# Transformer layer: windowed attention, gated recurrence, cross-attention and feed-forward network

A Trainium2 kernel in raw Bass for eight cores, and a series of changes to it. Each change is traced through the code, then its result is given.

`Prog` records every instruction with the keys it reads and writes, and from those keys it derives which operations an instruction must wait for; semaphores carry the waits between engines and DMAs. Weights stream through a ring of `NW` = 7 `wbuf` slots that `wslot` hands out in call order. For the twelve attention units, `weave` interleaves the projections of `att_dense` on the PE with the timed steps of normalisation (`nstep`) and of the previous unit's `att_side`. Input tiles pass through the `xst` buffers, are normalised into `hnA`, and are transposed into `hT`, or into `mnT` for the two memory tiles that `kv_dense` turns into `kcT` and `vc`. The recurrent heads, the merge, the cross-attention and the feed-forward stage follow, and they reuse the bytes of `R`.

## The inputs

The reference program's inputs, by name, type and shape, before any split over the cores:

~~~text
x: float32 [4, 2048, 2048]
mem: float32 [4, 256, 2048]
ln_mix_w: float32 [1, 2048]
w_in: float32 [1, 2048, 12800]
hg_norm_w: float32 [1, 128]
hg_lower_bounds: float32 [2, 1024]
w_branch_a: float32 [1, 512, 2048]
w_branch_b: float32 [1, 1024, 2048]
w_out: float32 [1, 2048, 2048]
ln_cross_w: float32 [1, 2048]
ln_mem_w: float32 [1, 2048]
wq_cross: float32 [1, 2048, 512]
wkv_cross: float32 [1, 2048, 1024]
wo_cross: float32 [1, 512, 2048]
ln_ffn_w: float32 [1, 2048]
w1: float32 [1, 2048, 5632]
w3: float32 [1, 2048, 5632]
w2: float32 [1, 5632, 2048]
ln_final_w: float32 [2048]
~~~

## The kernel

This version passes the check below. Parts that the changes do not touch are left out, as marked.

~~~python
import numpy as np
from contextlib import ExitStack
import concourse.bass as bass
import concourse.mybir as mybir
from concourse.bass_utils import run_bass_kernel_spmd
F32 = mybir.dt.float32
BF16 = mybir.dt.bfloat16
AF = mybir.ActivationFunctionType
ALU = mybir.AluOpType
ENGS = ("pe", "act", "dve", "pool", "sp")
D = 2048
T = 1024
EPS = 1e-6
NW = 7
SCALE = 128.0 ** -0.5
class Op:
    __slots__ = ("eng", "fn", "dma", "idx", "eidx", "deps", "seq", "dsem", "dval", "has_dep")
    def __init__(self, eng, fn, dma):
        self.eng = eng
        self.fn = fn
        self.dma = dma
        self.deps = []
        self.seq = None
        self.dsem = None
        self.dval = None
        self.has_dep = False
def flat(keys):
    out = []
    for k in keys:
        if isinstance(k, list):
            out.extend(k)
        else:
            out.append(k)
    return out
class Prog:
    N_DMA_SEMS = 40
    def __init__(self, nc):
        self.nc = nc
        self.ops = []
        self.last_w = {}
        self.readers = {}
        self.ecount = {e: 0 for e in ENGS}
    def op(self, eng, fn, reads=(), writes=(), dma=False):
        reads = flat(reads)
        writes = flat(writes)
        xk = [k for k in reads if isinstance(k, tuple) and k[0] in ("ps", "tb")]
        if xk:
            reads = [k for k in reads if k not in xk]
            writes = list(writes) + [k for k in xk if k not in writes]
        o = Op(eng, fn, dma)
        o.idx = len(self.ops)
        o.eidx = self.ecount[eng]
        self.ecount[eng] += 1
        deps = {}
        for k in reads:
            w = self.last_w.get(k)
            if w is not None:
                deps[w.idx] = (w, "raw")
        for k in writes:
            w = self.last_w.get(k)
            if w is not None and w.idx not in deps:
                deps[w.idx] = (w, "self" if k[0] == "cfj" else "waw")
            rd = self.readers.get(k)
            if rd:
                for r in rd.values():
                    if r.idx not in deps and r is not o:
                        deps[r.idx] = (r, "war")
        for k in reads:
# ... lines 69 to 73 left out
        for p, kind in deps.values():
            if (not p.dma) and p.eng == eng and not dma:
                if kind == "self" or (kind == "raw" and eng != "pe" and p.eidx >= o.eidx - 2):
                    o.deps.append(p)
                    p.has_dep = True
# ... lines 79 to 83 left out
    def pe(self, fn, reads=(), writes=()):
        return self.op("pe", fn, reads, writes)
    def act(self, fn, reads=(), writes=()):
        return self.op("act", fn, reads, writes)
    def dve(self, fn, reads=(), writes=()):
        return self.op("dve", fn, reads, writes)
    def pool(self, fn, reads=(), writes=()):
        return self.op("pool", fn, reads, writes)
    def dma(self, q, fn, reads=(), writes=()):
        return self.op(q, fn, reads, writes, dma=True)
    def emit(self, stack):
        nc = self.nc
        esem = {e: stack.enter_context(nc.semaphore("s_" + e)) for e in ENGS}
        dsems = [stack.enter_context(nc.semaphore("d%d" % i)) for i in range(self.N_DMA_SEMS)]
        cnt = {e: 0 for e in ENGS}
        dtot = [0] * self.N_DMA_SEMS
        NSW = 24
        nxt = {"sw": 0, "hw": 0}
        for o in self.ops:
            if o.dma:
# ... lines 104 to 111 left out
                o.dval = dtot[d]
            elif o.has_dep:
                cnt[o.eng] += 1
                o.seq = cnt[o.eng]
# ... lines 116 to 121 left out
        def run(ename, eng):
            waited_e = {e: 0 for e in ENGS}
            waited_d = [0] * self.N_DMA_SEMS
            for o in by_eng[ename]:
                need_e = {}
                need_d = {}
                for p in o.deps:
                    if p.dma:
                        need_d[p.dsem] = max(need_d.get(p.dsem, 0), p.dval)
                    else:
                        need_e[p.eng] = max(need_e.get(p.eng, 0), p.seq)
                if o.dma and o.dval > 16:
                    need_d[o.dsem] = max(need_d.get(o.dsem, 0), o.dval - 16)
                for e, v in need_e.items():
# ... lines 136 to 143 left out
                if o.dma:
                    ins.then_inc(dsems[o.dsem], 16)
                elif o.seq is not None:
                    ins.then_inc(esem[ename], 1)
            if ename == "sp":
# ... lines 149 to 156 left out
def sl(start, n, step=1):
    return slice(start, start + (n - 1) * step + 1, step)
def build():
    nc = bass.Bass("TRN2", target_bir_lowering=False)
    def din(name, shape):
        return nc.dram_tensor(name, shape, F32, kind="ExternalInput").ap()
# ... lines 163 to 180 left out
    y = nc.dram_tensor("y", [T, D], F32, kind="ExternalOutput").ap()
    def kview(w):
        return w.rearrange("(kc p) n -> p kc n", p=128)
    w_in_v = kview(w_in)
    with ExitStack() as st:
        P = Prog(nc)
        def sb(name, shape, dt):
            return st.enter_context(nc.sbuf_tensor(name, shape, dt))
        def ps(name, shape, dt):
            return st.enter_context(nc.psum_tensor(name, shape, dt))
        hT = sb("hT", [128, 2, 16, 1024], BF16)
        R = sb("R", [128, 16384], F32)
# ... lines 193 to 209 left out
        PB = [ps("P%d" % i, [128, 512], F32) for i in range(8)]
        Hprev = hT[:, 0].rearrange("p a b -> p (a b)")
        xs = R[:].rearrange("p (t d) -> p t d", t=8)
        def Rb(a, b):
            return R[:, a:b].bitcast(BF16)
        P.dma("sp", lambda e: e.dma_start(out=cf[:], in_=cst), writes=["cf"])
# ... lines 216 to 219 left out
        MBLK = cb[:, 128:256]
        ones = cb[:, 256:384]
        MSK = cb[:, 384:896]
# ... lines 223 to 228 left out
        P.act(lambda e: e.activation(out=hgl[:, 0:8], in_=hgl[:, 0:8], func=AF.Exp), reads=["hgl"], writes=["hgl"])
        P.dve(lambda e: e.tensor_scalar(out=hgl[:, 0:8], in0=hgl[:, 0:8], scalar1=1.0, scalar2=None, op0=ALU.add),
              reads=["hgl"], writes=["hgl"])
        P.dve(lambda e: e.reciprocal(out=hgl[:, 0:8], in_=hgl[:, 0:8]), reads=["hgl"], writes=["hgl"])
# ... lines 233 to 239 left out
        def wslot():
            k = ring[0] % NW
            ring[0] += 1
            return k
        def wdma(k, dst, src):
            P.dma("pool", lambda e: e.dma_start(out=dst, in_=src), writes=[("w", k)])
        def wload(src, a, b):
            k = wslot()
            dst = wbuf[k][:, 0:a * b].rearrange("p (a b) -> p a b", a=a)
            wdma(k, dst, src)
            return dst, ("w", k)
        pre = {}
        def prefetch(name, fn):
            if name not in pre:
                pre[name] = fn()
        def take(name, fn):
            if name not in pre:
                pre[name] = fn()
            return pre.pop(name)
        def mm(out, lhsT, rhs, start, stop, reads, writes, skip=False):
            P.pe(lambda e: e.matmul(out, lhsT, rhs, start=start, stop=stop, skip_group_check=skip), reads=reads, writes=writes)
        evc = [0]
        def evac(out, in_, reads, writes, eng=None):
            if eng is None:
                eng = "act" if evc[0] % 2 == 0 else "dve"
                evc[0] += 1
            if eng == "act":
                P.act(lambda e: e.copy(out=out, in_=in_), reads=reads, writes=writes)
            elif eng == "dve":
                P.dve(lambda e: e.tensor_copy(out=out, in_=in_), reads=reads, writes=writes)
            else:
                P.pool(lambda e: e.tensor_copy(out=out, in_=in_), reads=reads, writes=writes)
        def hkeys(w0, w1_):
            return [("h", t) for t in range(w0 // 128, (w1_ - 1) // 128 + 1)]
        def hw(kc, w0, n, step=1):
            half = w0 // 1024
            c0 = w0 % 1024
            if step == 1:
                return hT[:, half, kc, c0:c0 + n]
            return hT[:, half, kc, sl(c0, n, step)]
        o_attT = Rb(14336, 16384).rearrange("p (h n) -> p h n", h=4)
        acc = R[:, 12288:14336].rearrange("p (a n) -> p a n", a=2)
        mnT = Rb(10240, 12288).rearrange("p (a b) -> p a b", a=16)
        row0 = R[:, 3584:5632]
        xst = [R[:, 8192:10240], R[:, 10240:12288], R[:, 12288:14336], R[:, 14336:16384]]
        XK = [("xst", 0), ("xst", 1), "acc", "o_attT"]
        hnA = [(Rb(2560, 3584), ["hn0"]), (tmp4[:, 1024:2048].bitcast(BF16), [("tmpf", 2), ("tmpf", 3)])]
        XT = [8, 9, 10, 11, 12, 13, 14, 15, 7, 6, 5, 4, 3, 2, 1, 0, 16, 17]
        XS = [0, 1, 2, 3, 0, 1, 2, 3, 0, 1, 0, 1, 0, 1, 0, 1, 0, 0]
        def row_load(i):
            P.dma("sp", lambda e: e.dma_start(out=row0, in_=lnw[i:i + 1, :].broadcast_to([128, D])), writes=["row0"])
        def xin(i):
            t = XT[i]
            src = xp[t * 128:(t + 1) * 128, :] if t < 8 else (
                xo[(t - 8) * 128:(t - 7) * 128, :] if t < 16 else memb[(t - 16) * 128:(t - 15) * 128, :])
            P.dma("sp", lambda e: e.dma_start(out=xst[XS[i]], in_=src), writes=[XK[XS[i]]])
        def xnorm(i):
            k = XK[XS[i]]
            xi = xst[XS[i]]
            hn, hk = hnA[i % 2]
            c = rsv[:, i:i + 1]
            P.act(lambda e: e.activation(out=hn, in_=xi, func=AF.Square, accum_out=c), reads=[k], writes=hk + [("rs", i)])
            P.act(lambda e: e.activation(out=c, in_=c, func=AF.Ln, scale=1.0 / D, bias=epsc[:, 0:1]),
                  reads=[("rs", i), "epsc"], writes=[("rs", i)])
            P.act(lambda e: e.activation(out=c, in_=c, func=AF.Exp, scale=-0.5), reads=[("rs", i)], writes=[("rs", i)])
            P.dve(lambda e: e.scalar_tensor_tensor(out=hn, in0=xi, scalar=c, in1=row0, op0=ALU.mult, op1=ALU.mult),
                  reads=[k, ("rs", i), "row0"], writes=hk)
        def xtr(i):
            t = XT[i]
            hn, hk = hnA[i % 2]
            for g in range(2):
                b = 4 + g
                tb = PB[b][:, :].bitcast(BF16)
                for j in range(8):
                    kc = g * 8 + j
                    P.pe(lambda e, tb=tb, j=j, kc=kc: e.transpose(out=tb[:, j * 128:(j + 1) * 128],
                                                                  in_=hn[:, kc * 128:(kc + 1) * 128], identity=ident),
                         reads=hk + ["cb"], writes=[("ps", b)])
                if t < 16:
                    dst, dk = hT[:, t // 8, g * 8:(g + 1) * 8, (t % 8) * 128:(t % 8 + 1) * 128], ("h", t)
                else:
                    dst, dk = mnT[:, g * 8:(g + 1) * 8, (t - 16) * 128:(t - 15) * 128], ("xst", 1)
                evac(dst, tb.rearrange("p (a b) -> p a b", a=8), [("ps", b)], [dk], eng=("act", "dve")[g])
        banks = [[0, 1], 0]
        def use_banks(*b):
            banks[0] = list(b)
            banks[1] = 0
        def nbank():
            b = banks[0][banks[1] % len(banks[0])]
            banks[1] += 1
            return b
        MM512 = 0.22
        wkv_v = kview(wkv_c)
        def kv_dense(W):
            for hh in range(4):
                w, wk = W[hh // 2]
                b = nbank()
                for kc in range(16):
                    mm(PB[b][:, 0:256], w[:, kc, (hh % 2) * 128:(hh % 2 + 1) * 128], mnT[:, kc, :], kc == 0, kc == 15,
                       [wk, ("xst", 1)], [("ps", b)])
                evac(kcT[:, hh, :], PB[b][:, 0:256], [("ps", b)], ["kcT"])
                yield 8 * MM512
            for vb in range(2):
                w, wk = W[2 + vb]
                for mt in range(2):
                    b = nbank()
                    for kc in range(16):
                        mm(PB[b][:, 0:256], mnT[:, kc, mt * 128:(mt + 1) * 128], w[:, kc, :], kc == 0, kc == 15,
                           [wk, ("xst", 1)], [("ps", b)])
                    evac(vc[:, mt, vb * 256:(vb + 1) * 256], PB[b][:, 0:256], [("ps", b)], ["vc"])
                    yield 8 * MM512
        def att_load(hh, g):
            k = wslot()
            qk = wbuf[k][:, :].rearrange("p (kc t c) -> p kc t c", kc=16, t=2)
            qcol = g * 512 + hh * 128
            kcol = 1536 + g * 512 + hh * 128
            vcol = 3072 + g * 512 + hh * 128
            wdma(k, qk[:, :, 0, :], w_in_v[:, :, qcol:qcol + 128])
            wdma(k, qk[:, :, 1, :], w_in_v[:, :, kcol:kcol + 128])
            wv_, wvk = wload(w_in_v[:, :, vcol:vcol + 128], 16, 128)
            return qk, ("w", k), wv_, wvk
        HG_COL = {"f": 5632, "i": 6656, "q": 4608, "g": 7680}
        def hg_load(hp, nm):
            c0 = HG_COL[nm] + hp * 256
            return wload(w_in_v[:, :, c0:c0 + 256], 16, 256)
        def mg_load(cp):
            k = wslot()
            wab = wbuf[k]
            wa = wab[:, 0:1024].rearrange("p (a b) -> p a b", a=4)
            wb = wab[:, 1024:3072].rearrange("p (a b) -> p a b", a=8)
            wdma(k, wa, kview(w_ba)[:, :, cp * 256:(cp + 1) * 256])
            wdma(k, wb, kview(w_bb)[:, :, cp * 256:(cp + 1) * 256])
            ga, gak = wload(w_in_v[:, :, 8704 + cp * 256:8704 + (cp + 1) * 256], 16, 256)
            gb, gbk = wload(w_in_v[:, :, 10752 + cp * 256:10752 + (cp + 1) * 256], 16, 256)
            return wa, wb, ("w", k), ga, gak, gb, gbk
        AB = (0, 5632)
        def abuf(u):
            o = AB[u % 2]
            return Rb(o, o + 512), Rb(o + 512, o + 1536), Rb(o + 1536, o + 2560).rearrange("p (t d) -> p t d", d=128)
        def akey(u, n):
            return ("at" + n, u % 2)
        def att_dense(u, W):
# ... lines 382 to 384 left out
            rr = (1, 4, 8)[g]
            def proj(t, w0, dst, key):
                b = nbank()
                n = min(512, 2048 - w0) if g > 0 or w0 >= 1024 else 128
                for kc in range(16):
                    mm(PB[b][:, 0:n], qk[:, kc, t, :], hw(kc, w0, n), kc == 0, kc == 15, [kq] + hkeys(w0, w0 + n), [("ps", b)])
                    if kc % 4 == 3 and kc < 15:
                        yield 4 * MM512 * n / 512
                if rr == 1:
                    evac(dst, PB[b][:, 0:n], [("ps", b), "Rfree2"], [key])
                else:
                    evac(dst, PB[b][:, :].rearrange("p (m r) -> p r m", r=rr), [("ps", b), "Rfree2"], [key])
                yield 4 * MM512 * n / 512
            def kdst(w0):
                if g == 0:
                    c0 = w0 - 896
                    return k[:, c0:c0 + (512 if w0 >= 1024 else 128)]
                if g == 1:
                    n = (w0 - 512) // 512
                    return k[:, n * 512:(n + 1) * 512].rearrange("p (r m) -> p r m", r=4)
                half, sg = divmod(w0 // 512, 2)
                return k[:, half * 1024:(half + 1) * 1024].rearrange("p (r m) -> p r m", r=8)[:, :, sg * 64:(sg + 1) * 64]
            def vtiles(i0, lst):
                b = nbank()
                for i, (w0, step) in enumerate(lst):
                    hi = min(w0 + 128 * step, (w0 // 1024 + 1) * 1024)
                    for kc in range(16):
                        mm(PB[b][:, i * 128:(i + 1) * 128], hw(kc, w0, 128, step), wv_[:, kc, :], kc == 0, kc == 15,
                           [wvk] + hkeys(w0, hi), [("ps", b)])
                    if i < len(lst) - 1:
                        yield 4 * MM512
                n = len(lst)
                evac(V[:, i0:i0 + n, :], PB[b][:, 0:n * 128].rearrange("p (a b) -> p a b", a=n), [("ps", b), "Rfree2"],
                     [akey(u, "V")])
                yield 4 * MM512
            for th in range(2):
# ... lines 421 to 425 left out
                if g == 0:
                    yield from vtiles(1 + 4 * th, [(1024 + 128 * (4 * th + i), 1) for i in range(4)])
                elif g == 1:
                    yield from vtiles(4 + 4 * th, [(1024 + 512 * th + r, 4) for r in range(4)])
            if g == 2:
                for th in range(2):
                    yield from vtiles(8 + 4 * th, [(1024 + 4 * th + r, 8) for r in range(4)])
            if g == 0:
                yield from proj(1, 896, kdst(896), akey(u, "k"))
                yield from vtiles(0, [(896, 1)])
            elif g == 1:
                yield from proj(1, 512, kdst(512), akey(u, "k"))
                yield from vtiles(0, [(512 + r, 4) for r in range(4)])
# ... lines 439 to 443 left out
        def blocks(g, b):
            if g == 0:
                return [(2 * b, 2 * b), (2 * b + 1, 2 * b), (2 * b + 1, 2 * b + 1), (2 * b + 2, 2 * b + 1)]
            if g == 1:
                return [(b, 2 * b), (4 + b, 2 * b), (4 + b, 2 * b + 1), (8 + b, 2 * b + 1)]
            return [(2 * b, 2 * b), (8 + 2 * b, 2 * b), (2 * b + 1, 2 * b + 1), (8 + 2 * b + 1, 2 * b + 1)]
        def att_side(u):
# ... lines 451 to 453 left out
            def score(b):
                sb_ = 2 + b % 2
                E = tmp4[:, b * 256:(b + 1) * 256].bitcast(BF16)
# ... lines 457 to 461 left out
                if g == 2:
                    E2 = E.rearrange("p (a n) -> p a n", a=2)
                    M = MSK2.rearrange("p (a n) -> p a n", a=1).broadcast_to([128, 2, 256])
                elif g == 1 or b == 0:
                    E2, M = E, MSK
                else:
                    E2 = E.rearrange("p (a n) -> p a n", a=2)
                    M = MSK[:, 256:512].rearrange("p (a n) -> p a n", a=1).broadcast_to([128, 2, 256])
                P.dve(lambda e: e.tensor_tensor(out=E2, in0=E2, in1=M, op=ALU.mult), reads=[ek, "cb"], writes=[ek])
            def pv(b):
                pb_ = 6 + b % 2
                E = tmp4[:, b * 256:(b + 1) * 256].bitcast(BF16)
# ... lines 474 to 483 left out
                if g == 0:
                    dst = acc[:, :, b * 256:(b + 1) * 256]
                    P.dve(lambda e: e.tensor_copy(out=dst, in_=sv), reads=[("ps", pb_)], writes=["acc"])
                    return
                if g == 1:
                    dst = acc.rearrange("p a (m r) -> p a r m", r=4)[:, :, b, :]
                else:
                    dst = acc.rearrange("p a (m r) -> p a r m", r=8)[:, :, 2 * b:2 * b + 2, :]
                    sv = PB[pb_][:, :].rearrange("p (a r m) -> p a r m", a=2, r=2)
                P.dve(lambda e: e.tensor_tensor(out=dst, in0=dst, in1=sv, op=ALU.add), reads=[("ps", pb_), "acc"], writes=["acc"])
            score(0)
            yield
            score(1)
            yield
            pv(0)
            score(2)
            yield
            pv(1)
            score(3)
            yield
            pv(2)
            yield
            pv(3)
            if g == 2:
                P.act(lambda e: e.activation(out=acc[:, 1, :], in_=acc[:, 1, :], func=AF.Ln), reads=["acc"], writes=["acc"])
                P.act(lambda e: e.activation(out=acc[:, 1, :], in_=acc[:, 1, :], func=AF.Exp, scale=-1.0), reads=["acc"],
                      writes=["acc"])
                P.dve(lambda e: e.tensor_tensor(out=o_attT[:, hh, :], in0=acc[:, 0, :], in1=acc[:, 1, :], op=ALU.mult),
                      reads=["acc"], writes=["o_attT"])
            yield
        def weave(dense, side, at):
            acc_ = 0.0
            ev = sorted([(t, 0, side) for t in at], key=lambda x: x[0]) if not isinstance(side, list) else sorted(side, key=lambda x: x[0])
            n = 0
            while n < len(ev) and ev[n][0] <= 0:
                next(ev[n][2], None)
                n += 1
            for c in dense:
                acc_ += c
                while n < len(ev) and acc_ >= ev[n][0]:
                    next(ev[n][2], None)
                    n += 1
            while n < len(ev):
                next(ev[n][2], None)
                n += 1
            if not isinstance(side, list):
                for _ in side:
                    pass
        def steps(fns):
            for f in fns:
                f()
                yield
        row_load(0)
        for i in range(4):
            xin(i)
        W = att_load(0, 0)
        for i in range(4):
            xnorm(i)
            if i > 0:
                xtr(i - 1)
            if i + 4 < 9:
                xin(i + 4)
        use_banks(0, 1, 6, 7)
        def nstep(i):
            def f():
                if i + 1 < 16:
                    xnorm(i + 1)
                xtr(i)
                j = i + 5 if i < 5 else i + 3
                if (i < 5 or i >= 7) and j < 16:
                    xin(j)
            return f
        NST = {0: [(0.0, 3), (2.5, 4), (5.0, 5), (7.5, 6), (10.0, 7), (15.0, 8)],
               1: [(1.0, 9), (5.0, 10), (9.0, 11), (13.0, 12), (17.0, 13)], 2: [(1.0, 14), (6.0, 15)]}
        ATT_D = (22.5, 28.2, 35.2)
        prev = None
        for u in range(12):
            hh, g = divmod(u, 3)
            if u > 0:
                W = take(("att", u), lambda: att_load(*divmod(u, 3)))
            if u == 5:
                KW = [wload(wkv_v[:, :, i * 256:(i + 1) * 256], 16, 256) for i in range(4)]
            if u < 11 and u != 5:
                prefetch(("att", u + 1), lambda: att_load(*divmod(u + 1, 3)))
            elif u == 11:
                for nm in ("f", "i", "q"):
                    prefetch(("hg", 0, nm), lambda nm=nm: hg_load(0, nm))
            ev = []
            if u in NST:
                ns = steps([nstep(i) for _, i in NST[u]])
                ev += [(t, 0, ns) for t, _ in NST[u]]
            if u == 5:
                ms = steps([lambda: (row_load(2), xin(16)), lambda: xnorm(16), lambda: (xin(17), xtr(16)), lambda: xnorm(17),
                            lambda: xtr(17)])
                ev += [(t, 2, ms) for t in (1.0, 8.0, 12.0, 19.0, 23.0)]
            if prev is not None:
                use_banks(0, 1)
                D_ = ATT_D[g]
                ev += [(D_ * f, 1, prev) for f in (0.06, 0.2, 0.36, 0.52, 0.68, 0.84)]
            weave(att_dense(u, W), ev, None)
            if u == 5:
                prefetch(("att", 6), lambda: att_load(2, 0))
                for _ in kv_dense(KW):
                    pass
            prev = att_side(u)
        o_hgT = Rb(10240, 14336).rearrange("p (h n) -> p h n", h=8)
        BSZ = 2304
        BB0 = 3072
        P.dve(lambda e: e.memset(dummy[:, 1:2], 0.0),
              writes=[("atq", 0), ("atk", 0), ("atV", 0), "hn0", "row0", "Rfree2"])
        hgd = [0]
        def hbank():
            i = hgd[0] % 2
            hgd[0] += 1
            return i
        BA, BT, BKV = 3, 4, (5, 6)
        BOS = (7, 2)
        TT = PB[BT][:, :].bitcast(BF16)
        def slot(u):
            base = BB0 + (u % 3) * BSZ
            f = lambda a, n: R[:, base + a:base + a + n]
            b = lambda a, n: Rb(base + a, base + a + n)
            d = dict(s=u % 3)
            if u % 3 == 0:
                d["A"], d["B"], d["K"] = R[:, 0:1024], R[:, 1024:2048], R[:, 2048:3072]
                d["kl"], d["klT"], d["v"] = b(0, 512), b(512, 512), b(1024, 512)
            else:
                a0 = 512 * (u % 3 - 1)
                d["A"] = R[:, a0:a0 + 512]
                for i, n in enumerate(("B", "C", "K", "QS")):
                    d[n] = R[:, (i + 2) * 512:(i + 3) * 512]
                d["GS"] = f(0, 512)
# ... lines 616 to 620 left out
        def hg_key(u):
            F = lambda *i: [("hgf", k) for k in i]
            G = lambda *i: [("hgb", u % 3, k) for k in i]
            if u % 3 == 0:
                t = {"A": F(0, 1), "B": F(2, 3), "K": F(4, 5), "kl": G(0, 1), "klT": G(2, 3), "v": G(4, 5)}
            else:
                t = {"A": F(u % 3 - 1), "B": F(2), "C": F(3), "K": F(4), "QS": F(5), "GS": G(0, 1), "qe": G(2), "ke": G(3),
                     "keT": G(4), "v": G(5), "aT": G(6), "T": G(7, 8), "r": G(2, 3), "on": G(7, 8)}
            return lambda n: t[n]
        def hg_dense(u, W):
# ... lines 631 to 634 left out
            K = hg_key(u)
            (fw, fk), (iw, ik), (qw, qk_), (gw, gk) = W
            c1 = hgc[:, 8 + h:9 + h]
            def proj(w, wk, half, th, dst, key, fn, scale, span=0):
                b = hbank()
                hk = hkeys(half * 1024 + th * 512, half * 1024 + th * 512 + 512)
                for kc in range(16):
                    mm(PB[b][:, :], w[:, kc, j * 128:(j + 1) * 128], hT[:, half, kc, th * 512:(th + 1) * 512],
                       kc == 0, kc == 15, [wk] + hk, [("ps", b)])
                    if kc % 4 == 3 and kc < 15:
                        yield 4 * MM512
                P.act(lambda e: e.activation(out=dst, in_=PB[b][:, :], func=fn, scale=scale),
                      reads=[("ps", b), "Rfree2"], writes=[K(key)])
                yield 4 * MM512
            def vproj(half, t0, n):
                for g in range(n // 4):
                    b = hbank()
                    for i in range(4):
# ... lines 653 to 658 left out
                        if g * 4 + i + 1 == n - 2:
                            hg_ew2(u)
                    dst = d["v"][:, g * 512:(g + 1) * 512]
                    evac(dst, PB[b][:, :], [("ps", b), "Rfree2"], [K("v")], eng="act" if g == 0 else "dve")
                    yield 4 * MM512
            if kind == 0:
# ... lines 665 to 675 left out
        def hg_ew(u):
# ... lines 677 to 679 left out
            K = hg_key(u)
# ... lines 681 to 710 left out
        def hg_ew2(u):
            h, kind = divmod(u, 3)
            d = slot(u)
            K = hg_key(u)
# ... lines 715 to 728 left out
        def hg_side(u):
# ... lines 730 to 732 left out
            K = hg_key(u)
            U = hU[h % 2]
# ... lines 735 to 753 left out
            BO = BOS[u % 2]
# ... lines 755 to 772 left out
            for c in range(8):
                i, bk = c // 2, BKV[c % 2]
                P.dve(lambda e, c=c: e.tensor_scalar(out=d["T"][:, c, :], in0=U[:], scalar1=gv[:, c:c + 1], scalar2=None,
                                                     op0=ALU.mult), reads=[uk, ("hgv", u % 2)], writes=[K("T")])
                P.dve(lambda e, c=c, i=i, bk=bk: e.scalar_tensor_tensor(
# ... lines 778 to 792 left out
        def hg_rms(u):
            h, kind = divmod(u, 3)
            if u < 0 or kind == 0:
                return
            th = kind - 1
            d = slot(u)
            K = hg_key(u)
            BO = BOS[u % 2]
# ... lines 801 to 810 left out
        NU = 24
        HG_AT = {0: (5.0, 6.6, 12.0, 13.4), 1: (3.0, 4.5, 6.0), 2: (5.0, 6.6, 12.0, 13.4)}
        Wp = None
        for u in range(NU):
            h, kind = divmod(u, 3)
            hp = h // 2
            if u % 6 == 0:
                Wp = [take(("hg", hp, nm), lambda nm=nm: hg_load(hp, nm)) for nm in ("f", "i", "q", "g")]
                if hp < 3:
                    for nm in ("f", "i", "q"):
                        prefetch(("hg", hp + 1, nm), lambda nm=nm: hg_load(hp + 1, nm))
                else:
                    prefetch(("mg", 0), lambda: mg_load(0))
            if u == 0:
                weave(hg_dense(u, Wp), att_prev, (0.5, 1.3, 2.6, 3.5, 6.1, 7.9))
                P.dve(lambda e: e.memset(dummy[:, 2:3], 0.0),
                      writes=[("atq", 1), ("atk", 1), ("atV", 1), "acc", ("xst", 0), ("xst", 1), "Rfree2"] +
                      [("E", b) for b in range(4)] + [("tmpf", i) for i in range(4)])
            else:
# ... lines 830 to 832 left out
        HB = lambda s: [("hgb", s, i) for i in range(9)]
        XOLD = {0: [("hgf", i) for i in range(4)], 1: [("hgf", 4), ("hgf", 5)] + HB(0), 2: HB(0) + HB(1), 3: HB(1) + HB(2),
                4: HB(2), 5: [("oh", h, th) for h in range(4) for th in range(2)],
                6: [("oh", h, th) for h in range(4, 8) for th in range(2)], 7: ["o_attT"]}
        def x_load(t):
            P.dma("sp", lambda e: e.dma_start(out=xs[:, t, :], in_=xo[t * 128:(t + 1) * 128, :]),
                  writes=[("x", t, i) for i in range(4)] + XOLD[t])
        def load_row(i):
            k = wslot()
            dst = wbuf[k][:, :].bitcast(F32)
            P.dma("sp", lambda e: e.dma_start(out=dst, in_=lnw[i:i + 1, :].broadcast_to([128, D])), writes=[("w", k)])
            return dst, ("w", k)
        w_out_v = kview(w_out)
        def wout_load(nb, kh):
            return wload(w_out_v[:, kh * 8:(kh + 1) * 8, nb * 512:(nb + 1) * 512], 8, 512)
        def mg_gates(c, th, W):
            wa, wb, kab, ga, gak, gb, gbk = W
# ... lines 850 to 852 left out
            for i, (gw, gk) in enumerate(((ga, gak), (gb, gbk))):
                b = nbank()
                for kc in range(16):
                    mm(PB[b][:, :], gw[:, kc, (c % 2) * 128:(c % 2 + 1) * 128], hT[:, 1, kc, tsl], kc == 0, kc == 15,
                       [gk] + hk, [("ps", b)])
                    if kc % 4 == 3 and kc < 15:
                        yield 4 * MM512
                f = 2 * par + i
# ... lines 861 to 863 left out
        def mg_out(c, th, W):
# ... lines 865 to 867 left out
            m = []
            for i, (w, n, src, sk) in enumerate(((wa, 4, o_attT, lambda kc: "o_attT"), (wb, 8, o_hgT, lambda kc: ("oh", kc, th)))):
                b = nbank()
                for kc in range(n):
# ... lines 872 to 881 left out
        for cp in range(8):
            W = take(("mg", cp), lambda: mg_load(cp))
            if cp < 7:
                prefetch(("mg", cp + 1), lambda: mg_load(cp + 1))
            else:
                for nb in range(2):
                    for kh in range(2):
                        prefetch(("wout", nb, kh), lambda nb=nb, kh=kh: wout_load(nb, kh))
            if cp == 0:
                use_banks(0, 1)
                def first():
                    for th in range(2):
                        yield from mg_gates(0, th, W)
# ... lines 895 to 902 left out
            for c in (2 * cp, 2 * cp + 1):
                if c == 0:
                    continue
                for th in range(2):
                    for _ in mg_gates(c, th, W):
                        pass
                    mg_out(c, th, W)
        for t in (5, 6, 7, 0):
            x_load(t)
        def add_x(b, t, nb):
            P.dve(lambda e: e.tensor_tensor(out=xs[:, t, nb * 512:(nb + 1) * 512], in0=xs[:, t, nb * 512:(nb + 1) * 512],
                                            in1=PB[b][:, :], op=ALU.add), reads=[("ps", b), ("x", t, nb)], writes=[("x", t, nb)])
        sqc = [0]
        def sq_x(t, nb):
            z = sqc[0] % 4
            sqc[0] += 1
            P.act(lambda e: e.activation(out=cf[:, z * 256:(z + 1) * 256].bitcast(BF16), in_=xs[:, t, nb * 512:(nb + 1) * 512], func=AF.Square,
                                         accum_out=ssv[:, t * 4 + nb:t * 4 + nb + 1]),
                  reads=[("x", t, nb)], writes=["cf", ("cfj", z), ("ss", t)])
        def rstd_x(t):
            s4 = t * 4
            P.dve(lambda e: e.tensor_tensor(out=ssv[:, s4:s4 + 2], in0=ssv[:, s4:s4 + 2], in1=ssv[:, s4 + 2:s4 + 4], op=ALU.add),
                  reads=[("ss", t)], writes=[("ss", t)])
            P.dve(lambda e: e.tensor_tensor(out=rsv[:, t:t + 1], in0=ssv[:, s4:s4 + 1], in1=ssv[:, s4 + 1:s4 + 2], op=ALU.add),
                  reads=[("ss", t)], writes=[("rs", t)])
            P.act(lambda e: e.activation(out=rsv[:, t:t + 1], in_=rsv[:, t:t + 1], func=AF.Ln, scale=1.0 / D, bias=epsc[:, 0:1]),
                  reads=[("rs", t), "epsc"], writes=[("rs", t)])
            P.act(lambda e: e.activation(out=rsv[:, t:t + 1], in_=rsv[:, t:t + 1], func=AF.Exp, scale=-0.5),
                  reads=[("rs", t)], writes=[("rs", t)])
        def scale_x(t, out, row, rk, wkeys, c0=0, n=D):
            P.dve(lambda e: e.scalar_tensor_tensor(out=out, in0=xs[:, t, c0:c0 + n], scalar=rsv[:, t:t + 1], in1=row[:, c0:c0 + n],
                                                   op0=ALU.mult, op1=ALU.mult),
                  reads=[("x", t, i) for i in range(c0 // 512, (c0 + n) // 512)] + [("rs", t), rk], writes=wkeys)
        def transpose_x(t, hn, hk):
            for g in range(2):
                b = 6 + g
                tb = PB[b][:, :].bitcast(BF16)
                for j in range(8):
                    kc = g * 8 + j
                    P.pe(lambda e, tb=tb, j=j, kc=kc: e.transpose(out=tb[:, j * 128:(j + 1) * 128],
                                                                  in_=hn[:, kc * 128:(kc + 1) * 128], identity=ident),
                         reads=[hk, "cb"], writes=[("ps", b)])
                evac(hT[:, 1, g * 8:(g + 1) * 8, t * 128:(t + 1) * 128], tb.rearrange("p (a b) -> p a b", a=8),
                     [("ps", b)], [("h", 8 + t)], eng="act")
# ... lines 947 to 949 left out
        hnA2 = [(tmp4[:, i * 1024:(i + 1) * 1024].bitcast(BF16), [("tmpf", 2 * i), ("tmpf", 2 * i + 1)]) for i in range(2)]
        row1 = None
        for nb in range(4):
            wh = [take(("wout", nb, kh), lambda: None) for kh in range(2)]
            if nb == 0:
                for kh in range(2):
                    prefetch(("wout", 2, kh), lambda: wout_load(2, kh))
                row1 = load_row(1)
            elif nb == 1:
                for kh in range(2):
                    prefetch(("wout", 3, kh), lambda: wout_load(3, kh))
            elif nb == 2:
                for i in range(2):
                    prefetch(("wq", i), lambda: wload(wq_v[:, :, i * 256:(i + 1) * 256], 16, 256))
            else:
                for i in range(2):
                    prefetch(("wo", i), lambda: wload(wo_v[:, :, i * 1024:(i + 1) * 1024], 4, 1024))
            order = (1, 2, 3, 4, 5, 6, 7, 0) if nb == 0 else range(8)
            for t in order:
                b = nbank()
                for kc in range(16):
                    w, wk = wh[kc // 8]
                    mm(PB[b][:, :], hT[:, 0, kc, t * 128:(t + 1) * 128], w[:, kc % 8, :], kc == 0, kc == 15,
                       [wk, ("mT", kc)], [("ps", b)])
                add_x(b, t, nb)
                sq_x(t, nb)
                if nb == 3 and t > 0:
                    rstd_x(t - 1)
                    scale_x(t - 1, hnA2[(t - 1) % 2][0], row1[0], row1[1], hnA2[(t - 1) % 2][1])
# ... lines 979 to 985 left out
        ocT = bufY.rearrange("p (h n) -> p h n", h=4)
        wq = [take(("wq", i), lambda: None) for i in range(2)]
        wo2 = [take(("wo", i), lambda: None) for i in range(2)]
        row3 = load_row(3)
        def q_proj(hh, th):
            w, wk = wq[hh // 2]
            j = hh % 2
            b = nbank()
            for kc in range(16):
                mm(PB[b][:, :], w[:, kc, j * 128:(j + 1) * 128], hT[:, 1, kc, th * 512:(th + 1) * 512],
                   kc == 0, kc == 15, [wk] + hkeys(1024 + th * 512, 1536 + th * 512), [("ps", b)])
            evac(qcT[:, hh, th * 512:(th + 1) * 512], PB[b][:, :], [("ps", b)], [("qc", hh, th), ("mT", 8 + hh)],
                 eng="dve" if th == 0 else "act")
        ecr = [tmpf[i].bitcast(BF16).rearrange("p (m n) -> p m n", m=2) for i in range(2)]
        def c_score(hh, th, sbk):
            par = hh % 2
            for mt in range(2):
                b = sbk[mt]
                mm(PB[b][:, :], kcT[:, hh, mt * 128:(mt + 1) * 128], qcT[:, hh, th * 512:(th + 1) * 512], True, True,
                   ["kcT", ("qc", hh, th)], [("ps", b)])
                P.act(lambda e, b=b, mt=mt: e.activation(out=ecr[par][:, mt, :], in_=PB[b][:, :], func=AF.Exp, scale=SCALE),
                      reads=[("ps", b)], writes=[("tmpf", par)])
# ... lines 1008 to 1041 left out
        def wo_piece(t, n2):
            w, wk = wo2[n2 // 2]
            b = nbank()
            for kc in range(4):
                mm(PB[b][:, :], ocT[:, kc, t * 128:(t + 1) * 128], w[:, kc, (n2 % 2) * 512:(n2 % 2 + 1) * 512], kc == 0, kc == 3,
                   [wk, ("oc", kc, t // 4)], [("ps", b)])
            add_x(b, t, n2)
            sq_x(t, n2)
        def hn_scale(t):
            ap, k, old = hnB[t % 4]
            scale_x(t, ap, row3[0], row3[1], [k] + old)
        def hn_tr(t):
            transpose_x(t, hnB[t % 4][0], hnB[t % 4][1])
        def wo_tile(t):
            for n2 in range(4):
                wo_piece(t, n2)
                if n2 == 1 and t > 0:
                    rstd_x(t - 1)
            if t > 0:
                hn_scale(t - 1)
# ... lines 1062 to 1076 left out
        UOLD = [[("qc", hh, th) for hh in (0, 1) for th in range(2)], [("qc", hh, th) for hh in (2, 3) for th in range(2)],
                [("oc", hh, th) for hh in (0, 1) for th in range(2)], [("oc", hh, th) for hh in (2, 3) for th in range(2)]]
        w1_v, w3_v, w2_v = kview(w1), kview(w3), kview(w2)
        NFB = 22
        sic = [0]
        def ffn_load(fb):
            return wload(w1_v[:, :, fb * 256:(fb + 1) * 256], 16, 256) + wload(w3_v[:, :, fb * 256:(fb + 1) * 256], 16, 256)
# ... lines 1084 to 1098 left out
        def w2_load(fb):
            return wload(w2_v[:, fb * 2:(fb + 1) * 2, :], 2, 2048)
        def ffn_down(fbs, ws, t, nb):
            b = nbank()
            n = 0
            for (w2b, w2k), fb in zip(ws, fbs):
                for j in range(2):
                    mm(PB[b][:, :], uT[fb % 4][:, j, t * 128:(t + 1) * 128], w2b[:, j, nb * 512:(nb + 1) * 512], n == 0,
                       n == 2 * len(fbs) - 1, [w2k, ("uT", fb % 4, t // 4)], [("ps", b)])
                    n += 1
            add_x(b, t, nb)
# ... lines 1110 to 1125 left out
        for fp in range(NFB // 2 - 2):
            for fb in (2 * fp + 2, 2 * fp + 3):
                W = ffn_load(fb)
# ... lines 1129 to 1136 left out
        for fb in (NFB - 2, NFB - 1):
            W = ffn_load(fb)
# ... lines 1139 to 1146 left out
        def store(t, c0, n):
            ks = [("x", t, i) for i in range(c0 // 512, (c0 + n) // 512)]
            scale_x(t, xs[:, t, c0:c0 + n], rowf, "rowf", ks, c0, n)
            P.dma("sp", lambda e: e.dma_start(out=y[t * 128:(t + 1) * 128, c0:c0 + n], in_=xs[:, t, c0:c0 + n]),
                  reads=ks, writes=[("y", t, c0)])
# ... lines 1152 to 1184 left out
_NC_CACHE = {}
# ... lines 1186 to 1216 left out
def kernel(**inputs):
    if "nc" not in _NC_CACHE:
        _NC_CACHE["nc"] = build()
    nc = _NC_CACHE["nc"]
    in_maps = _prep_inputs(inputs)
    res = run_bass_kernel_spmd(nc, in_maps, core_ids=list(range(8)))
    out = np.zeros((4, 2048, D), np.float32)
    for c in range(8):
        b, h = c // 2, c % 2
        out[b, h * T:(h + 1) * T] = res.results[c]["y"]
    return out
~~~

## The check

Each version is built for the chip and then run in the instruction-level simulator with its race detector on. The run must end, and the outputs must be finite and agree with the reference within bounds. A version can fail by a data race (a PSUM bank conflict among them), a semaphore race, a deadlock, NaN or inf, wrong values, a read of memory that it has not written, or a refusal by the build. The simulator fills memory that was never written with NaN and refuses most reads of bytes that still belong to an earlier tile.

## Change 1, to the kernel above

~~~diff
--- before.py
+++ after.py
@@ -554,7 +554,7 @@
                     xin(j)
             return f
         NST = {0: [(0.0, 3), (2.5, 4), (5.0, 5), (7.5, 6), (10.0, 7), (15.0, 8)],
-               1: [(1.0, 9), (5.0, 10), (9.0, 11), (13.0, 12), (17.0, 13)], 2: [(1.0, 14), (6.0, 15)]}
+               1: [(1.0, 9), (5.0, 10), (9.0, 11), (13.0, 12), (17.0, 13)], 2: [(1.0, 14), (6.0, 15), (13.0, 16), (20.0, 17)]}
         ATT_D = (22.5, 28.2, 35.2)
         prev = None
         for u in range(12):
~~~

The change adds two timed steps, `nstep(16)` and `nstep(17)`, to the `NST[2]` schedule of the third attention unit. Two things are to be checked: whether the `mnT` data that `kv_dense` reads comes only from the `u == 5` calls of `xtr(16)` and `xtr(17)`, and whether the added `xtr` calls write `R[:, 10240:12288]` only after `xnorm(15)` has read `xst[1]`.

`kv_dense(KW)` is called under `if u == 5:`, after `weave` has run every remaining event of that unit. Among those events the `ms` steps call `xtr(16)`, which writes `mnT` columns 0 to 127, and `xtr(17)`, columns 128 to 255, each in two groups of eight kc. All 16 × 256 positions are therefore rewritten. The steps added to unit 2 transpose what `hnA[0]` and `hnA[1]` hold then, the rows of `xnorm(14)` and `xnorm(15)`. That data is written memory, and the later pass replaces it under the same key `("xst", 1)`.

The four `NST[2]` steps share one generator `ns`, so they run as 14, 15, 16, 17. `nstep(14)` records `xnorm(15)`, which reads `xst[1]` under `("xst", 1)`. `nstep(16)` and `nstep(17)` skip `xnorm`, since `i + 1 < 16` is false, and load nothing, since `j` is 19 or 20. Their evacuations write `("xst", 1)`: the first takes a "war" edge to those reads, and each later one takes a "waw" edge to the one before it. `XS[16]` and `XS[17]` are 0, so no later `xin` writes these bytes.

Verdict: it passes the check.

Result: the version passed the check.

## Change 2, to the kernel above

~~~diff
--- before.py
+++ after.py
@@ -550,7 +550,7 @@
                     xnorm(i + 1)
                 xtr(i)
                 j = i + 5 if i < 5 else i + 3
-                if (i < 5 or i >= 7) and j < 16:
+                if (i < 5 or i >= 7) and j < 18:
                     xin(j)
             return f
         NST = {0: [(0.0, 3), (2.5, 4), (5.0, 5), (7.5, 6), (10.0, 7), (15.0, 8)],
~~~

The change raises the bound in `nstep` so that `xin(16)` and `xin(17)` are also issued during units 1 and 2. Two things are to be checked: whether the added loads into `xst[0]` come after `xnorm(14)` has read that buffer and touch no other live bytes, and whether `xnorm(16)` and `xnorm(17)` at `u == 5` each read the tile loaded for them.

For i of 5 and above `nstep` sets `j = i + 3`. The new bound lets i = 13, a step of `NST[1]`, call `xin(16)`, and i = 14, in `NST[2]`, call `xin(17)`; i = 15 gives 18 and stops. `XS[16]` and `XS[17]` are both 0, so both loads write `xst[0]`, `R[:, 8192:10240]`. Its last earlier load is `xin(14)`, and `nstep(13)` records `xnorm(14)` ahead of `xin(16)`, so the key `("xst", 0)` gives a "war" edge; `xin(17)` then follows `xin(16)` by "waw". The odd `abuf` ends at 5632 + 2560 = 8192 and `xst[1]` begins at 10240, so no other buffer is touched.

The test `i + 1 < 16` is unchanged, so nothing normalises the early loads. At u = 5 the first `ms` step calls `row_load(2)` and `xin(16)` again, which makes tile 16 the last write of `("xst", 0)` when `xnorm(16)` reads it. `xin(17)` is recorded after that read and waits for it, and `xnorm(17)` comes next. Each normalisation reads its own tile.

Verdict: it passes the check.

Result: the version passed the check.

## Change 3, on top of change 2

~~~diff
--- before.py
+++ after.py
@@ -318,7 +318,7 @@
                 if t < 16:
                     dst, dk = hT[:, t // 8, g * 8:(g + 1) * 8, (t % 8) * 128:(t % 8 + 1) * 128], ("h", t)
                 else:
-                    dst, dk = mnT[:, g * 8:(g + 1) * 8, (t - 16) * 128:(t - 15) * 128], ("xst", 1)
+                    dst, dk = mnT[:, g * 8:(g + 1) * 8, (t - 16) * 128:(t - 15) * 128], "o_attT"
                 evac(dst, tb.rearrange("p (a b) -> p a b", a=8), [("ps", b)], [dk], eng=("act", "dve")[g])
         banks = [[0, 1], 0]
         def use_banks(*b):
@@ -336,7 +336,7 @@
                 b = nbank()
                 for kc in range(16):
                     mm(PB[b][:, 0:256], w[:, kc, (hh % 2) * 128:(hh % 2 + 1) * 128], mnT[:, kc, :], kc == 0, kc == 15,
-                       [wk, ("xst", 1)], [("ps", b)])
+                       [wk, "o_attT"], [("ps", b)])
                 evac(kcT[:, hh, :], PB[b][:, 0:256], [("ps", b)], ["kcT"])
                 yield 8 * MM512
             for vb in range(2):
@@ -345,7 +345,7 @@
                     b = nbank()
                     for kc in range(16):
                         mm(PB[b][:, 0:256], mnT[:, kc, mt * 128:(mt + 1) * 128], w[:, kc, :], kc == 0, kc == 15,
-                           [wk, ("xst", 1)], [("ps", b)])
+                           [wk, "o_attT"], [("ps", b)])
                     evac(vc[:, mt, vb * 256:(vb + 1) * 256], PB[b][:, 0:256], [("ps", b)], ["vc"])
                     yield 8 * MM512
         def att_load(hh, g):
@@ -546,7 +546,9 @@
         use_banks(0, 1, 6, 7)
         def nstep(i):
             def f():
-                if i + 1 < 16:
+                if i + 1 < 18:
+                    if XT[i + 1] == 16:
+                        row_load(2)
                     xnorm(i + 1)
                 xtr(i)
                 j = i + 5 if i < 5 else i + 3
@@ -554,7 +556,7 @@
                     xin(j)
             return f
         NST = {0: [(0.0, 3), (2.5, 4), (5.0, 5), (7.5, 6), (10.0, 7), (15.0, 8)],
-               1: [(1.0, 9), (5.0, 10), (9.0, 11), (13.0, 12), (17.0, 13)], 2: [(1.0, 14), (6.0, 15)]}
+               1: [(1.0, 9), (5.0, 10), (9.0, 11), (13.0, 12), (17.0, 13)], 2: [(1.0, 14), (6.0, 15), (13.0, 16), (20.0, 17)]}
         ATT_D = (22.5, 28.2, 35.2)
         prev = None
         for u in range(12):
~~~

The change tracks `mnT` under the key `"o_attT"` and adds steps that normalise and transpose tiles 16 and 17 in unit 2, keeping the `u == 5` pass. Two things are to be checked: whether `mnT` writes stay ordered after the `xst[1]` reads of `xnorm(15)`, which use `("xst", 1)`, and whether `kv_dense` reads only what the `u == 5` pass wrote.

`mnT` still covers `R[:, 10240:12288]`, the bytes of `xst[1]`, while its writes carry `"o_attT"`, so no key links them to `xnorm(15)`. `xnorm(15)`, recorded in `nstep(14)`, reads `xst[1]` in a Square on ACT and then in a DVE operation that waits for ACT through `("rs", 15)`. The transposes of `xtr(15)` read that operation's output in `hnA[1]`, so the PE waits for both reads. `xtr(16)` comes later on the PE, where the Trainium skill's page "PSUM — Partial Sum Buffer" has matmuls start and complete in program order. Its evacuations wait for it through `("ps", 4)` and `("ps", 5)`. `XS[16]` and `XS[17]` are 0, so no later `xin` writes there.

In unit 2 `xin(17)` replaces tile 16 in `xst[0]` before `xnorm(16)`, so that pass puts tile 17's rows in `mnT` columns 0 to 127. At u = 5 the `ms` steps load each tile just ahead of its `xnorm` and rewrite columns 0 to 127 and 128 to 255 for all 16 kc. `kv_dense`, recorded afterwards, reads `"o_attT"`, last written by `xtr(17)`.

Verdict: it passes the check.

Result: the version passed the check.

## Change 4, to the kernel above

~~~diff
--- before.py
+++ after.py
@@ -561,9 +561,9 @@
             hh, g = divmod(u, 3)
             if u > 0:
                 W = take(("att", u), lambda: att_load(*divmod(u, 3)))
-            if u == 5:
+            if u == 2:
                 KW = [wload(wkv_v[:, :, i * 256:(i + 1) * 256], 16, 256) for i in range(4)]
-            if u < 11 and u != 5:
+            if u < 11 and u != 2:
                 prefetch(("att", u + 1), lambda: att_load(*divmod(u + 1, 3)))
             elif u == 11:
                 for nm in ("f", "i", "q"):
~~~

The change loads the four `KW` weight blocks at `u == 2` rather than `u == 5` and moves the skipped prefetch there, leaving `kv_dense` at `u == 5`. Two things are to be checked: whether the `KW` slots of the `NW`-deep ring still hold their blocks when `kv_dense` reads them, and whether unit 3's load inside `take` lands only in slots already read.

Units 0, 1 and 2 hold ring slots 0 and 1, 2 and 3, 4 and 5. At u = 2 `KW` takes slots 6, 0, 1 and 2, whose earlier contents have been read. `kv_dense(KW)` still runs at u = 5, and the ring moves on before it. At u = 3 `take` loads unit 3 into 3 and 4, and the prefetch puts unit 4 into 5 and 6. At u = 4 unit 5 goes into 0 and 1, and at u = 5 the prefetch, no longer skipped there, puts unit 6 into 2 and 3.

Slots 6, 0, 1 and 2 have thus all been rewritten. Each load records a write of `("w", k)`, so `kv_dense` waits for the newest load and multiplies with attention weights. Slots 0 and 2 hold whole `qk` blocks, and slots 6 and 1 have their first 2048 elements replaced by V weights. No race arises; `kcT` and `vc` are simply wrong.

Unit 3's load is harmless: slot 3 was last read by `att_dense(1, W)` and slot 4 by `att_dense(2, W)`, both recorded earlier.

Verdict: it gives wrong values.

Result: the version gave wrong values.

~~~text
output 0 (4, 2048, 2048): relative error 1.434e-01 (under 2e-2 is asked for); farthest at (3, 1069, 1109): -2.7354118824005127 for -1.596182107925415
~~~

## Change 5, on top of change 3

~~~diff
--- before.py
+++ after.py
@@ -279,13 +279,13 @@
             return hT[:, half, kc, sl(c0, n, step)]
         o_attT = Rb(14336, 16384).rearrange("p (h n) -> p h n", h=4)
         acc = R[:, 12288:14336].rearrange("p (a n) -> p a n", a=2)
-        mnT = Rb(10240, 12288).rearrange("p (a b) -> p a b", a=16)
+        mnT = Rb(14336, 16384).rearrange("p (a b) -> p a b", a=16)
         row0 = R[:, 3584:5632]
         xst = [R[:, 8192:10240], R[:, 10240:12288], R[:, 12288:14336], R[:, 14336:16384]]
         XK = [("xst", 0), ("xst", 1), "acc", "o_attT"]
         hnA = [(Rb(2560, 3584), ["hn0"]), (tmp4[:, 1024:2048].bitcast(BF16), [("tmpf", 2), ("tmpf", 3)])]
         XT = [8, 9, 10, 11, 12, 13, 14, 15, 7, 6, 5, 4, 3, 2, 1, 0, 16, 17]
-        XS = [0, 1, 2, 3, 0, 1, 2, 3, 0, 1, 0, 1, 0, 1, 0, 1, 0, 0]
+        XS = [0, 1, 2, 3, 0, 1, 2, 3, 0, 1, 0, 1, 0, 1, 0, 1, 0, 1]
         def row_load(i):
             P.dma("sp", lambda e: e.dma_start(out=row0, in_=lnw[i:i + 1, :].broadcast_to([128, D])), writes=["row0"])
         def xin(i):
@@ -559,32 +559,29 @@
                1: [(1.0, 9), (5.0, 10), (9.0, 11), (13.0, 12), (17.0, 13)], 2: [(1.0, 14), (6.0, 15), (13.0, 16), (20.0, 17)]}
         ATT_D = (22.5, 28.2, 35.2)
         prev = None
+        kvW = []
         for u in range(12):
             hh, g = divmod(u, 3)
             if u > 0:
                 W = take(("att", u), lambda: att_load(*divmod(u, 3)))
-            if u == 5:
-                KW = [wload(wkv_v[:, :, i * 256:(i + 1) * 256], 16, 256) for i in range(4)]
-            if u < 11 and u != 5:
+            if u < 11:
                 prefetch(("att", u + 1), lambda: att_load(*divmod(u + 1, 3)))
-            elif u == 11:
+            else:
                 for nm in ("f", "i", "q"):
                     prefetch(("hg", 0, nm), lambda nm=nm: hg_load(0, nm))
             ev = []
             if u in NST:
                 ns = steps([nstep(i) for _, i in NST[u]])
                 ev += [(t, 0, ns) for t, _ in NST[u]]
-            if u == 5:
-                ms = steps([lambda: (row_load(2), xin(16)), lambda: xnorm(16), lambda: (xin(17), xtr(16)), lambda: xnorm(17),
-                            lambda: xtr(17)])
-                ev += [(t, 2, ms) for t in (1.0, 8.0, 12.0, 19.0, 23.0)]
             if prev is not None:
                 use_banks(0, 1)
                 D_ = ATT_D[g]
                 ev += [(D_ * f, 1, prev) for f in (0.06, 0.2, 0.36, 0.52, 0.68, 0.84)]
+            if u == 0:
+                pass
             weave(att_dense(u, W), ev, None)
-            if u == 5:
-                prefetch(("att", 6), lambda: att_load(2, 0))
+            if u == 2:
+                KW = [wload(wkv_v[:, :, i * 256:(i + 1) * 256], 16, 256) for i in range(4)]
                 for _ in kv_dense(KW):
                     pass
             prev = att_side(u)
~~~

The change moves `mnT` to the `o_attT` bytes, keeps prefetching at every unit, and runs the `KW` loads and `kv_dense` after `weave` at `u == 2`. Two things are to be checked: whether unit 3's `wbuf` slots keep their weights through the `KW` and unit 4 loads until `att_dense(3, W)` reads them, and whether `xin(17)` refills `xst[1]` only after `xnorm(15)` has read it.

Units 0, 1 and 2 hold ring slots 0 and 1, 2 and 3, 4 and 5. At u = 2 the prefetch gives unit 3 slot 6 for `qk` and slot 0 for V. After `weave`, `KW` takes slots 1, 2, 3 and 4, all of them read by then. At u = 3 the prefetch of unit 4 runs ahead of `weave(att_dense(u, W), ev, None)` and takes slot 5 for `qk` and slot 6 for V.

Slot 6 still holds unit 3's `qk`, laid out as 16 kc × 2 × 128 = 4096 elements. The V load fills 16 × 128 = 2048 of them, which are kc 0 to 7 of both queries and keys. It is recorded as the last write of `("w", 6)`, so the matmuls of `att_dense(3, W)` wait for it and project half of the contraction with unit 4's V weights. No race arises, but head 1's scores in group 0 are wrong and enter `acc`.

The second place holds: `nstep(14)` records `xnorm(15)` before `xin(17)`, and both use `("xst", 1)`, so the refill waits for those reads.

Verdict: it gives wrong values.

Result: the version gave wrong values.

~~~text
output 0 (4, 2048, 2048): relative error 2.221e-02 (under 2e-2 is asked for); farthest at (3, 10, 1881): -2.1273462772369385 for -1.5010557174682617
~~~
